# A change to a kernel

A Trainium2 kernel in raw Bass. Each change is traced through the code before it is run; then its result is given, and at the end why.

## The inputs

From the reference program:

~~~python
D_MODEL = 2048
BATCH = 1
SEQ = 256
DEPTH = 1
GLA_HEADS = 4
GLA_DK = (D_MODEL // 2) // GLA_HEADS
GLA_DV = D_MODEL // GLA_HEADS
GLA_GATE_RANK = 16
GLA_GATE_NORMALIZER = 16.0
GLA_CHUNK = 64
MLA_HEADS = 16
MLA_Q_RANK = D_MODEL // 4
MLA_KV_RANK = 512
MLA_NOPE = 128
MLA_ROPE = 64
MLA_V = 128
ROPE_THETA = 10000.0
Q_BLOCK = 128
FFN_HIDDEN = ((8 * D_MODEL // 3 + 255) // 256) * 256
NORM_EPS = 1e-6
N_MOD = 6
IN_WIDTHS = (GLA_HEADS * GLA_DK, GLA_HEADS * GLA_DK, GLA_HEADS * GLA_DV, GLA_HEADS * GLA_DV,
             GLA_GATE_RANK, MLA_Q_RANK, MLA_KV_RANK, MLA_ROPE, D_MODEL, D_MODEL)
IN_TOTAL = sum(IN_WIDTHS)
DEPTH_2 = 2
HEAD_DIM = 128
RET_HEADS = 6
RET_W = RET_HEADS * HEAD_DIM
RET_CHUNK = 128
DIFF_HEADS = 4
DIFF_QK = HEAD_DIM // 2
DIFF_W = DIFF_HEADS * HEAD_DIM
LRU_W = 768
LRU_BLOCKS = 8
LRU_BW = LRU_W // LRU_BLOCKS
CONV_W = 4
LRU_C = 8.0
D_MIX = RET_W + DIFF_W + LRU_W
D_IN = sum(SPLIT_SIZES)
EPS = 1e-6
_drawn_inputs = setup_inputs
def setup_inputs(seed=0):
    out = dict(first_inputs(seed))
    for name, value in second_inputs(seed + 1).items():
        if name != "x":
            out[name + "_2"] = value
    return out
def setup_inputs(seed=0):
    import zlib
    import numpy as np
    out = dict(_drawn_inputs(seed))
    spreads = {}
    factors = {'norm_mix_g': 5.543,
     'gla_onorm_g': 8.0,
     'mla_q_norm_g': 8.0,
     'mla_kv_norm_g': 8.0,
     'norm_ffn_g': 4.69,
     'lru_ba_2': 49.81,
     'lru_bx_2': 25.188}
    for name, (base, spread) in spreads.items():
        noise = np.random.default_rng([zlib.crc32(name.encode()), seed]).standard_normal(out[name].shape)
        drawn = base * np.exp(spread * noise) if base else spread * noise
        out[name] = __import__('jax').numpy.asarray(drawn.astype(out[name].dtype))
    for name, factor in factors.items():
        out[name] = (out[name] * factor).astype(out[name].dtype)
    return out
~~~

## The kernel

This version passes the check below. Parts that the changes do not touch are left out, as marked.

~~~python
import math
from contextlib import ExitStack
from typing import NamedTuple
import numpy as np
import concourse.bass as bass
from concourse import mybir
F32 = mybir.dt.float32
F32R = mybir.dt.float32r
I32 = mybir.dt.int32
ACT = mybir.ActivationFunctionType
ALU = mybir.AluOpType
AX_X = mybir.AxisListType.X
P = 128
S = 256
D = 2048
KD = D // P
# ... lines 17 to 36 left out
def two_pi_parts():
    parts, rest = [], 2.0 * math.pi
# ... lines 39 to 81 left out
    def wait_ge(self, sem, v):
        if v > self.met.get(sem.name, 0):
            self.eng.wait_ge(sem, v)
            self.met[sem.name] = v
# ... lines 86 to 90 left out
    def then_inc(self, sem, v):
        self.counts[sem.name] = self.counts.get(sem.name, 0) + v
    def wait_ge(self, sem, v):
        pass
# ... lines 95 to 111 left out
LOOK = 3
MSCALE = float(192) ** -0.5
GROUPS = ((0, 4), (1, 5), (2, 6), (3, 7), (12, 13), (14, 15), (16, 17), (18, 19), (8, 9), (10, 11), (20, 21), (22, 23))
OUT_OF = {b: (g, h) for g, blocks in enumerate(GROUPS) for h, b in enumerate(blocks)}
HALVES = [("xo", 3), ("w2", 0, 3), ("w2", 1, 3)]
BORDERS = [("fg", 0), ("rvg", 1, 0), ("q", 0, 0)]
GLA_AV = ("gla", 63)
GLA_ORDER = [(lv, half) for lv in range(8) for half in range(2)]
# ... lines 120 to 130 left out
def make_jobs(I):
# ... lines 132 to 136 left out
    def gemm(kind, args, src, K, N, stat, turned=False, kn=2, order=None, k0=0, adds=None):
        order = order or tuple(range(k0, k0 + K, kn))
        job = {"kind": kind, "args": args, "name": (kind, *args), "K": K, "N": N, "stat": stat, "turned": turned, "kn": kn, "order": order,
               "adds": adds, "no": len(jobs),
               "chunks": [{"gemm": True, "kn": kn, "first": False, "N": N * kn // 2, "src": src(k)} for k in order]}
# ... lines 142 to 215 left out
    for job, ci in units + [(job, ci) for job in quarters[3][:6] for ci in range(len(job["chunks"]))]:
        job["chunks"][ci]["first"] = True
    more = [(job, ci) for job in adas[4:10] for ci in range(KD)]
# ... lines 219 to 225 left out
    for job, ci in rest:
# ... lines 227 to 237 left out
def make_chunks(units):
    chunks, last, loads = [], {}, {}
    n_w = n_ada = 0
    for n, (job, ci) in enumerate(units):
# ... lines 242 to 244 left out
        c.update(job=job, ci=ci, n=n, slot=s, here=16 * loads[s], before=last.get(s))
# ... lines 246 to 254 left out
def stage_steps(sid):
    kind, args = sid[0], sid[1:]
    def step(*parts, need=()):
        return (list(parts), list(need))
# ... lines 259 to 282 left out
    if kind == "gla":
        steps = [step(("gla_z", (), 0), ("gla_sc", (8, 0), 1), need=[("evac", "q", 1), ("evac", "k", 1)]), step(("gla_sc", (8, 1), 1))]
        steps += [step(("gla_sum", (p,), 1), need=[("gk", 5)]) for p in range(4)]
        steps += [step(("gla_diff", GLA_ORDER[0], 0)), step(("gla_exp", GLA_ORDER[0], 0))]
        for i, x in enumerate(GLA_ORDER):
            ahead = GLA_ORDER[i + 1:i + 2]
            steps += [step(("gla_qk", x, 0), *[("gla_diff", y, 0) for y in ahead]), step(*[("gla_exp", y, 0) for y in ahead]), step(("gla_sc", x, 1))]
        for h in range(4):
            for t in range(2):
                turn = [("gla_og", (4 * h + 2 * t - 6,), 1)] if 2 * h + t in (3, 4, 5, 6) else []
                steps += [step(("gla_av", (h, t), 1), *turn, need=[("evac", "v", 0), ("evac", "g", h)])]
        return steps + [step(("gla_og", (k,), 1)) for k in range(8, KD, 2)]
# ... lines 295 to 299 left out
        before = [("pair", p - 1, 7)] if p else []
        turned = [("pair", p - 1, 9)] if p else []
        return [step(("pr_rope", (p,), 0), ("pr_qn", (p,), 1), need=before), idle, step(("pr_kn", (p,), 1)), step(("pr_rr", (p,), 1)),
                step(("pr_sc", (p, 0), 1), need=turned), step(("pr_sc", (p, 1), 1)), step(("pr_nrm", (p, 0), 0)), step(("pr_nrm", (p, 1), 0)),
                idle, step(("pr_pt", (p,), 2), need=[("pair", p - 1, 11)] if p else []), idle, step(("pr_av", (p,), 1), need=[("evac", "gb", 3)] if p >= 4 else [])]
    if kind == "mt":
# ... lines 306 to 314 stand in the diff
    if kind == "fx":
        (j,) = args
        return [idle, idle, step(("fx_T", (j, 0), 1)), step(("fx_T", (j, 1), 1))]
    if kind == "hx":
        (j,) = args
# ... lines 320 to 338 left out
    if kind == "ret":
        l, which = args
        steps = []
# ... lines 342 to 349 left out
    if kind == "diff":
        (l,) = args
        steps = []
# ... lines 353 to 357 left out
    if kind == "lend":
# ... lines 359 to 361 left out
        steps = []
# ... lines 363 to 368 left out
def make_timeline(jobs, units, chunks):
# ... lines 370 to 375 left out
    def step():
        for a in list(active):
            sid, i, steps = a
            parts, need = steps[i]
            if any(x not in done for x in need):
                continue
            for name, args, n in parts:
                got = []
                for _ in range(n):
                    b = rank[0] % 4
                    rank[0] += 1
                    got.append(Use(b, bank_n[b]))
                    bank_n[b] += 1
                uses[(name, *args)] = got
                line.append((name, args))
            done.add((*sid, i))
            a[1] += 1
            if a[1] == len(steps):
                done.add(sid)
                active.remove(a)
                if sid[0] == "adaf":
                    launch("fnorm", sid[1])
                if sid == ("fnorm", 3):
                    launch("tables")
                if sid[0] == "lx" and sid[2] == 1:
                    launch("lru", sid[1])
                if sid[0] == "lfirst":
                    done.add(("layer", 0))
                    launch("lres")
                if sid[0] == "lend" and sid[1] == 0:
                    done.add(("layer", 1))
# ... lines 407 to 412 left out
    def stat_need(job, k):
# ... lines 414 to 430 left out
        if s == "h1":
# ... lines 432 to 438 left out
    weights_at, prep = [0], 0
    for c in chunks:
        weights_at.append(weights_at[-1] + c["gemm"])
    late = {1, 2, 3}
    launch("start")
    for n, (job, ci) in enumerate(units):
        if job["name"] in BORDERS and ci == 0:
# ... lines 446 to 452 stand in the diff
            if not c["gemm"] and c["ci"] == 0:
                was = j["seq"] - (2 if j["seq"] < 4 else 1)
                if was in late:
                    late.remove(was)
                    launch("adaf", was)
                if was >= 0:
                    until(("adaf", was) if was < 4 else ("ada", was))
            line.append(("prep", (prep,)))
            if not c["gemm"] and c["ci"] == KD - 1 and j["seq"] >= 4:
                launch("ada", j["seq"])
            prep += 1
# ... lines 464 to 466 left out
        if job["kind"] == "ada" and ci == KD - 1 and job["seq"] in late:
            late.remove(job["seq"])
            launch("adaf", job["seq"])
        if job["kind"] != "ada":
            kind, args = job["kind"], job["args"]
            if ci == 0:
# ... lines 473 to 528 left out
def program(nc, ctx, I, CST, LVL, MSK, out):
    def sem(name):
        return ctx.enter_context(nc.semaphore(name))
    def sems(name, n):
        return [sem(f"{name}{i}") for i in range(n)]
    jobs, units = make_jobs(I)
    chunks = make_chunks(units)
    line, uses = make_timeline(jobs, units, chunks)
    job_of = {job["name"]: job for job in jobs}
    d_raw = sems("d_raw", NFIRST)
# ... lines 539 to 545 stand in the diff
    tp_full, tp_act, tp_dve = sems("tp_full", 4), sems("tp_act", 4), sems("tp_dve", 4)
    act_self, dve_self = sem("act_self"), sem("dve_self")
    ss_done, pow_in, pow_out = sem("ss_done"), sem("pow_in"), sem("pow_out")
    h_hi, h_lo, xn_done, d_fp = sem("h_hi"), sem("h_lo"), sem("xn_done"), sem("d_fp")
    ang_done, sin_done, cos_done, lam_sum, lam_exp, lam_done, clam_ln, clam_done = (
        sem(n) for n in ("ang_done", "sin_done", "cos_done", "lam_sum", "lam_exp", "lam_done", "clam_ln", "clam_done"))
    pgt_one, gk_ln_done, loga_done, krs_done, gla_diff_done, gla_exp_done, gla_qk_done, gla_zero = (
        sem(n) for n in ("pgt_one", "gk_ln_done", "loga_done", "krs_done", "gla_diff_done", "gla_exp_done", "gla_qk_done", "gla_zero"))
    rr_done, sx_max, sx_exp, sx_norm, m_done, x2_done, xnf_done = (
        sem(n) for n in ("rr_done", "sx_max", "sx_exp", "sx_norm", "m_done", "x2_done", "xnf_done"))
    x3_done, x3g_done, x_done, rs_done, x_add, diag_done = (
        sem(n) for n in ("x3_done", "x3g_done", "x_done", "rs_done", "x_add", "diag_done"))
    lx_pad, xc_done, lru_exp, lru_tanh, lru_sum, lru_sqrt, scan_done = (
        sem(n) for n in ("lx_pad", "xc_done", "lru_exp", "lru_tanh", "lru_sum", "lru_sqrt", "scan_done"))
    mxg_hi, mxg_lo, rope_done, ret_scale, ret_gate = (sem(n) for n in ("mxg_hi", "mxg_lo", "rope_done", "ret_scale", "ret_gate"))
    df_max, df_exp, df_mix, krt_zero, dk_zero = (sem(n) for n in ("df_max", "df_exp", "df_mix", "krt_zero", "dk_zero"))
    values, counts = {}, {}
    counting = [True]
    def note(sem_, *name):
        if counting[0]:
            values[name] = counts[sem_.name]
    def at(*name):
        return values.get(name, 1) if counting[0] else values[name]
# ... lines 569 to 592 left out
    HH, HL = H2[:, :, 0, :], H2[:, :, 1, :]
    x_off = used[0]
    X = take("xs", [2, D])
    cst = take("cst", [NCST])
    gcol = take("gcol", [256])
    modc = take("modc", [4, KD])
# ... lines 599 to 603 left out
    stat = take("stat", [800])
# ... lines 605 to 615 left out
    def scol(n, *name):
        if name not in scols:
            a = sum(m for _, m in scols.values())
            assert a + n <= 800
            scols[name] = (a, n)
        a, n = scols[name]
        return stat[:, a:a + n]
# ... lines 623 to 662 left out
    XN, GFB, XQ = w1("xn", 0, [2, D]), w1("gfb", 76, [D]), w1("xq", 68, [2, 512])
    AH, AL = w1("ah", 0, [24, S], F32R), w1("al", 24, [24, S], F32R)
    SL, hraw2 = [w1(f"sl{i}", 56 + 4 * i, [2, 512]) for i in range(2)], w1("hraw2", 64, [2, 2, S])
# ... lines 666 to 699 left out
    def first_use(*name):
        return uses[name][0]
# ... lines 702 to 726 left out
    def pe_program(e):
# ... lines 728 to 732 left out
        def empty(u):
            w.wait_ge(tp_act[u.b], at0("tpa", u.b, u.r - 1))
            w.wait_ge(tp_dve[u.b], at0("tpd", u.b, u.r - 1))
            return TP[u.b]
        def taken_act(u):
            w.wait_ge(tp_act[u.b], at("tpa", *u))
        def taken_dve(u):
            w.wait_ge(tp_dve[u.b], at("tpd", *u))
# ... lines 741 to 744 left out
        def quad(bk, src, n=2):
# ... lines 746 to 751 left out
        def rows(us):
            (u,) = us
            w.wait_ge(d_first, at("first"))
# ... lines 755 to 757 left out
        def ada_mod(us, seq):
            (u,) = us
            bk = empty(u)
            w.wait_ge(d_first, at("first"))
# ... lines 762 to 765 left out
        def ada_out(us, seq, h):
# ... lines 767 to 770 left out
                mm(bk[:, :], ones, a, True, True).then_inc(tp_full[u.b], 1)
                return
            for n in range(4):
                last = mm(bk[:, n:n + 1], a[:, n * P:(n + 1) * P], ones[:, 0:1], True, True)
            last.then_inc(tp_full[u.b], 1)
# ... lines 776 to 782 stand in the diff
            (u,) = us
            w.wait_ge(xn_done, 2)
            bk = empty(u)
            quad(bk, lambda a, t: X[:, t, (2 * pair + a) * P:(2 * pair + a + 1) * P]).then_inc(tp_full[u.b], 1)
        def gk_la(us, t):
# ... lines 788 to 869 left out
        def pr_sc(us, p, h):
# ... lines 871 to 873 left out
            for part in ("pr_qn", "pr_kn", "pr_rr"):
                taken_act(first_use(part, p))
            taken_act(first_use("gk_krt"))
# ... lines 877 to 888 left out
        def pr_av(us, p):
            (u,) = us
            bk, kv = empty(u), KV[p % 2]
            for h in range(2):
                c0 = h * S
                taken_act(uses["pr_pt", p][h])
# ... lines 895 to 897 left out
        def mt_T(us, j, h):
            (u,) = us
            bk = empty(u)
            w.wait_ge(m_done, 2 * j + 2)
            quad(bk, lambda a, t: M[:, j, t, (2 * h + a) * P:(2 * h + a + 1) * P]).then_inc(tp_full[u.b], 1)
# ... lines 903 to 909 stand in the diff
            bk = empty(u)
            result_dve("fu", j)
            quad(bk, lambda a, t: SL[j % 2][:, t, (2 * h + a) * P:(2 * h + a + 1) * P]).then_inc(tp_full[u.b], 1)
        def x_T(u, pair):
            bk = empty(u)
            quad(bk, lambda a, t: X[:, t, (2 * pair + a) * P:(2 * pair + a + 1) * P]).then_inc(tp_full[u.b], 1)
# ... lines 916 to 921 left out
        def le_y(us):
            for j, u in enumerate(us):
                w.wait_ge(x_add, at("x_add", 0, j))
                mm(empty(u)[:, :], ident, X[:, 1, j * 512:(j + 1) * 512], True, False)
# ... lines 926 to 985 left out
        def df_S(us, l, h, c):
            (u,) = us
            bk, rows = empty(u), slice(0, P) if h < 2 else slice(64 * c, 64 * c + 64)
# ... lines 989 to 991 left out
            for t in range(2):
                c0, n = (0, P) if t == 0 else (P, S)
                last = mm(bk[:, c0:c0 + n], DQT[rows, h, t * P:(t + 1) * P], DKT[c if h < 2 else 0][rows, h, 0:n], True, True)
# ... lines 995 to 1002 left out
        def df_V(us, l, h):
            (u,) = us
            bk, vc = empty(u), slice(h * P, (h + 1) * P)
            taken_act(first_use("df_T", l, h))
# ... lines 1007 to 1009 left out
            mm(bk[:, P:S], DPT[:, S:384], DV[:, 1, vc], False, True).then_inc(tp_full[u.b], 1)
        def df_X(us, l, h):
            (u,) = us
            bk, vc = empty(u), slice(h * P, (h + 1) * P)
            taken_dve(first_use("df_V", l, h))
# ... lines 1015 to 1020 stand in the diff
                return HH[:, k, :], HL[:, k, :]
            if s in ("h0", "h1"):
                u = first_use("hx_T" if s == "h0" else "le_T", k // 2)
                taken_act(u)
                taken_dve(u)
                return HH[:, k, :], HL[:, k, :]
            if s == "og":
                u, (hi, lo), i = first_use("gla_og", k // 2 * 2), (OGH, OGL), k
            elif s in ("lq", "lk"):
                u, (hi, lo), i = first_use("lat_T", s[1], k // 2 * 2), LAT[s[1]], k
            elif s == "ot":
                u, (hi, lo), i = first_use("pr_av", k // 2), OT[k // 8], k % 8
            elif s == "mt":
                u, (hi, lo), i = first_use("mt_T", k // 4, k % 4 // 2), MT[k // 8], k % 8
            elif s == "a":
# ... lines 1036 to 1043 left out
            taken_act(u)
            taken_dve(u)
            return hi[:, i, :], lo[:, i, :]
        def unit(us, n):
            c = chunks[n]
            job, ci = c["job"], c["ci"]
# ... lines 1050 to 1093 left out
        parts = dict(rows=rows, warm=warm, ada_mod=ada_mod, ada_out=ada_out, fn_T=fn_T, gk_la=gk_la, gk_kr=gk_kr, gk_krt=gk_krt,
# ... lines 1095 to 1100 left out
    def act_program(e):
        w = Once(e)
        def fn(o, i, f, scale=1.0, bias=None, accum=None):
            kw = {"scale": scale}
            if bias is not None:
                kw["bias"] = bias
            if accum is not None:
                kw["accum_out"] = accum
            return e.activation(o, i, f, **kw)
        def copy(o, i, scale=None):
            return fn(o, i, ACT.Copy) if scale is None else fn(o, i, ACT.Identity, scale=scale)
        def full(u):
            w.wait_ge(tp_full[u.b], u.r + 1)
            return TP[u.b]
# ... lines 1115 to 1117 left out
        def own():
            n_self[0] += 1
            return n_self[0]
# ... lines 1121 to 1126 left out
        def first_loads():
            e.dma_start(cst[:, P:], CST[:, P:]).then_inc(d_first, 16)
            def rows(dst, r0, ap, n, width=P):
# ... lines 1130 to 1155 left out
        def gains():
            u = first_use("rows")
            w.wait_ge(tp_act[u.b], at("tpa", *u))
        def rows(us):
            (u,) = us
            bk = full(u)
            copy(gcol[:, 0:NR1], bk[:, 0:NR1]).then_inc(tp_act[u.b], 1)
            copy(gcol[0:BW, NR1:NR1 + NR2], bk[0:BW, 128:128 + NR2]).then_inc(tp_act[u.b], 1)
            note(tp_act[u.b], "tpa", *u)
        def x_sq(us):
            ss = scol(2, "x_ss")
            w.wait_ge(d_x, 32)
            fn(xsq[:, :], X[:, 0, :], ACT.Square, accum=ss[:, 0:1]).then_inc(act_self, 1)
            w.wait_ge(act_self, own())
            fn(xsq[:, :], X[:, 1, :], ACT.Square, accum=ss[:, 1:2]).then_inc(ss_done, 1)
            note(ss_done, "ss", "x_ss")
        def x_norm(us, t):
            w.wait_ge(pow_out, at("pow", "x"))
            fn(X[:, t, :], X[:, t, :], ACT.Identity, scale=scol(2, "x_rs")[:, t:t + 1]).then_inc(xn_done, 1)
        def prep(us, n):
            c = chunks[n]
# ... lines 1177 to 1182 left out
            copy(WHI[:, slot, :, 0:N], raw_at(c, plain=True)[:, :, 0:N]).then_inc(hi_done, 1)
        def ada_out(us, seq, h):
# ... lines 1185 to 1188 left out
            bk = full(u)
            if v == 3:
                copy(modc[:, 2, 4 * jb:4 * jb + 4], bk[:, 0:4]).then_inc(tp_act[u.b], 1)
            else:
                copy((GM if v == 2 else GF)[:, jb * 512:(jb + 1) * 512], bk[:, :]).then_inc(tp_act[u.b], 1)
# ... lines 1194 to 1200 stand in the diff
                fn(hr[:, s, n, :], bk[:, n * S:(n + 1) * S], ACT.Identity, scale=modc[:, scale, k + n:k + n + 1],
                   bias=modc[:, shift, k + n:k + n + 1]).then_inc(tp_act[u.b], 1)
            note(tp_act[u.b], "tpa", *u)
        def norm_hi(u, pair, hr, was):
            w.wait_ge(tp_act[u.b], at("tpa", *u))
            copy(HH[:, 2 * pair:2 * pair + 2, :], hr[:, pair % 2, :, :]).then_inc(h_hi, 1)
            note(h_hi, "h", was, pair)
        def fn_mod(us, pair):
            m = first_use("ada_mod", pair // 2)
            w.wait_ge(tp_dve[m.b], at("tpd", *m))
            norm_T(first_use("fn_T", pair), pair, hraw, 1, 0, "h")
        def fn_hi(us, pair):
            norm_hi(first_use("fn_T", pair), pair, hraw, "h")
        def t_sin(us):
            w.wait_ge(ang_done, 1)
            fn(SIN[:, :, :], ang[:, :, :], ACT.Sin).then_inc(sin_done, 1)
            fn(nrnd[:, :, :], ang[:, :, :], ACT.Sin, scale=0.5).then_inc(sin_done, 1)
# ... lines 1218 to 1221 left out
        def t_cexp(us):
# ... lines 1223 to 1225 left out
            fn(clam[0:BW, 0, :], clam[0:BW, 0, :], ACT.Exp, scale=-1.0).then_inc(act_self, 1)
            clam_exp[0] = own()
        def t_cln(us):
            w.wait_ge(act_self, clam_exp[0])
            fn(clam[0:BW, 0, :], clam[0:BW, 0, :], ACT.Ln, bias=cst[0:BW, C_UNIT:C_UNIT + 1]).then_inc(clam_ln, 1)
        gk_exp = []
        def gk_la(us, t):
            for n, u in enumerate(us):
# ... lines 1234 to 1237 left out
                w.wait_ge(tp_act[u.b], at("tpa", *u))
                fn(la, la, ACT.Exp, scale=-1.0).then_inc(act_self, 1)
                gk_exp.append(own())
        def gk_ln(us, t):
            w.wait_ge(act_self, gk_exp[-1])
            fn(LOGA[:, t, :], LOGA[:, t, :], ACT.Ln, bias=unit_col).then_inc(gk_ln_done, 1)
        def gk_kr(us):
            (u,) = us
            copy(GKR[:, :, :], tok_pairs(full(u)[:, 0:P])).then_inc(tp_act[u.b], 1)
            note(tp_act[u.b], "tpa", *u)
        def gk_krt(us):
# ... lines 1249 to 1251 left out
            for h in range(2):
                r = slice(64 * h, 64 * h + 64)
                copy(KRT[h][r, :], bk[r, 0:S]).then_inc(tp_act[u.b], 1)
# ... lines 1255 to 1289 left out
        def hi_pair(u, hi, k, scales):
            bk = full(u)
            for n in range(2):
                copy(hi[:, k + n, :], bk[:, n * S:(n + 1) * S], scale=scales[n]).then_inc(tp_act[u.b], 1)
# ... lines 1294 to 1298 left out
        def lat_T(us, name, k):
            u = first_use("gla_av", 3, 1)
            w.wait_ge(tp_dve[u.b], at("tpd", *u))
            w.wait_ge(krs_done, at("krs"))
            hi_pair(us[0], LAT[name][0], k, [gc((G_QN if name == "q" else G_KVN) + k + n) for n in range(2)])
        def pr_qn(us, p):
# ... lines 1305 to 1308 left out
            copy(QNT[:, :, :], tok_pairs(bk[:, :])).then_inc(tp_act[u.b], 1)
            note(tp_act[u.b], "tpa", *u)
        def pr_kn(us, p):
            (u,) = us
            copy(KNT[:, :, :], tok_pairs(full(u)[:, :])).then_inc(tp_act[u.b], 1)
            note(tp_act[u.b], "tpa", *u)
        def pr_rr(us, p):
            (u,) = us
            copy(QRT[:, :], full(u)[:, 0:S]).then_inc(tp_act[u.b], 1)
            note(tp_act[u.b], "tpa", *u)
        def pr_sc(us, p, h):
            nm, sm = scol(2, "pr_nm", p, h), scol(2, "pr_sm", p, h)
            w.wait_ge(sx_max, at("sx_max", p, h))
            for n in range(2):
                fn(SX[h][:, CUT[n]], SX[h][:, CUT[n]], ACT.Exp, bias=nm[:, n:n + 1], scale=MSCALE, accum=sm[:, n:n + 1]).then_inc(sx_exp, 1)
            note(sx_exp, "sx_exp", p, h)
        def pr_pt(us, p):
            for h, u in enumerate(us):
# ... lines 1327 to 1329 left out
                copy(PT[h][:, :], bk[:, 0:384]).then_inc(tp_act[u.b], 1)
                note(tp_act[u.b], "tpa", *u)
        def pr_av(us, p):
            (u,) = us
            copy(OT[p // 4][0][:, 2 * p % 8:2 * p % 8 + 2, :], tok_pairs(full(u)[:, :])).then_inc(tp_act[u.b], 1)
            note(tp_act[u.b], "tpa", *u)
        def mt_T(us, j, h):
            (u,) = us
# ... lines 1338 to 1351 stand in the diff
            bk = full(u)
            if j >= 6:
                w.wait_ge(mm_done, job_of["dn", 0, 3]["chunks"][-1]["w"] + 1)
            copy(AH[:, k:k + 2, :], tok_pairs(bk[:, :])).then_inc(tp_act[u.b], 1)
            note(tp_act[u.b], "tpa", *u)
        def hx_T(us, pair):
            w.wait_ge(d_fp, 1)
            hi_pair(us[0], HH, 2 * pair, [cact[:, 1, 2 * pair + n:2 * pair + n + 1] for n in range(2)])
        def le_T(us, pair):
            hi_pair(us[0], HH, 2 * pair, [gc(G_PRE + 16 + 2 * pair + n) for n in range(2)])
        def lf_sq(us, j):
            ss = scol(8, "lf_ss")
            for t in range(2):
# ... lines 1365 to 1367 left out
                fn(XQ[:, t, :], X[:, t, j * 512:(j + 1) * 512], ACT.Square, accum=ss[:, 4 * t + j:4 * t + j + 1]).then_inc(ss_done, 1)
                note(ss_done, "ss", "lf_sq", j, t)
        def lf_x(us, j):
            w.wait_ge(pow_out, at("pow", "lf"))
            w.wait_ge(ss_done, at("ss", "lf_sq", j, 1))
            for t in range(2):
                x = X[:, t, j * 512:(j + 1) * 512]
                copy(x, x, scale=scol(2, "lf_rs")[:, t:t + 1]).then_inc(x_done, 1)
            note(x_done, "x_done", j)
        yj_last = [0]
        def le_sq(us, j):
            ss = scol(8, "le_ss")
            w.wait_ge(x_add, at("x_add", 0, j))
            for n in range(2):
# ... lines 1382 to 1385 left out
                fn(YJ[:, :], X[:, n, j * 512:(j + 1) * 512], ACT.Square, accum=ss[:, 4 * n + j:4 * n + j + 1]).then_inc(ss_done, 1)
                note(ss_done, "ss", "le_sq", j, n)
                yj_last[0] = at("ss", "le_sq", j, n)
        def le_y(us):
            for j, u in enumerate(us):
                copy(X[:, 1, j * 512:(j + 1) * 512], full(u)[:, :]).then_inc(tp_act[u.b], 1)
                note(tp_act[u.b], "tpa", *u)
        def row_scale(l):
            if l == 0:
                w.wait_ge(rs_done, 1)
            else:
                w.wait_ge(pow_out, at("pow", "ls", 1))
# ... lines 1398 to 1416 left out
        def lru_e(us, l, hb):
# ... lines 1418 to 1423 left out
            for m in range(4):
                ci = 8 * l + m0 + m
                fn(LA[0:BW, m, :], LXT[0:BW, m0 + m, 0:S], ACT.Exp, scale=clam[0:BW, 0, ci:ci + 1]).then_inc(lru_exp, 1)
            note(lru_exp, "lru_exp", l, hb)
        def lru_a(us, l, hb):
            m0 = 4 * hb
            w.wait_ge(lru_exp, at("lru_exp", l, hb))
            for m in range(4):
                ci = 8 * l + m0 + m
# ... lines 1433 to 1497 left out
        def evac(us, no):
# ... lines 1499 to 1572 left out
            elif kind in ("lx", "lg", "dq", "dk", "rqk"):
# ... lines 1574 to 1582 left out
                for n in range(2):
                    fn(st[:, n, 0:N], ps[n][:, 0:N], ACT.Silu if kind == "lg" else ACT.Identity, scale=rs[:, n:n + 1]).then_inc(gp_act[g], 1)
            elif kind in ("dv", "dg"):
                rs = row_scale(args[0])
                w.wait_ge(scan_done, at("scan", args[0], 1))
                for n in range(2):
                    fn((DV if kind == "dv" else DG)[:, n, :], ps[n][:, :], ACT.Identity if kind == "dv" else ACT.Silu,
                       scale=rs[:, n:n + 1]).then_inc(gp_act[g], 1)
            elif kind == "rvg":
                l, j = args
                rs = row_scale(l)
                for dst, f, a in ((RV, ACT.Identity, 0), (RG, ACT.Silu, 768)):
                    c0, c1 = max(a, 512 * j), min(a + 768, 512 * j + 512)
                    for n in range(2 if c0 < c1 else 0):
                        fn(dst[:, n, c0 - a:c1 - a], ps[n][:, c0 - 512 * j:c1 - 512 * j], f, scale=rs[:, n:n + 1]).then_inc(gp_act[g], 1)
            elif kind == "w2":
# ... lines 1599 to 1603 left out
                for n in range(2):
                    if n:
                        w.wait_ge(mm_done, job["chunks"][-1]["w"] + 1)
# ... lines 1607 to 1612 left out
        def after_dve(job):
            kind, args = job["kind"], job["args"]
            if kind == "xo":
                ss = scol(8, "xo_ss")
                for n in range(2):
                    w.wait_ge(x2_done, 2 * args[0] + n + 1)
                    if args[0] or n:
                        w.wait_ge(ss_done, at("ss", "xo", args[0] - 1 + n, 1 - n))
                    fn(XJ[:, :], X[:, n, args[0] * 512:(args[0] + 1) * 512], ACT.Square,
                       accum=ss[:, 4 * n + args[0]:4 * n + args[0] + 1]).then_inc(ss_done, 1)
                    note(ss_done, "ss", "xo", args[0], n)
            if kind == "dn" and args[0] == 1:
                ss, j = scol(8, "dn_ss"), args[1]
                for n in range(2):
                    w.wait_ge(x3_done, at("x3", 1, j) - 1 + n)
                    if j or n:
# ... lines 1629 to 1635 stand in the diff
                     rt_V=rt_V, rt_T=rt_T, df_S=df_S, df_T=df_T, df_V=df_V, df_X=df_X, evac=evac)
        for name, args in line:
            if name in parts:
                parts[name](uses.get((name, *args)), *args)
    def dve_program(e):
        w = Once(e)
        n_self = [0]
        def tt(o, a, b, op):
            return e.tensor_tensor(o, a, b, op)
        def ts(o, i, s1, s2, op0, op1=None):
            return e.tensor_scalar(o, i, s1, None, op0) if s2 is None else e.tensor_scalar(o, i, s1, s2, op0, op1)
        def stt(o, a, s, b, op0, op1):
            return e.scalar_tensor_tensor(out=o, in0=a, scalar=s, in1=b, op0=op0, op1=op1)
        def own():
            n_self[0] += 1
            return n_self[0]
        def full(u):
            w.wait_ge(tp_full[u.b], u.r + 1)
            return TP[u.b]
        def read(u):
            w.wait_ge(tp_full[u.b], u.r + 1)
        def taken_act(u):
            w.wait_ge(tp_act[u.b], at("tpa", *u))
        def gains():
            taken_act(first_use("rows"))
        def rms(ss, n, name, was):
            ts(scol(ss.shape[1], *name), ss, 1.0 / n, EPS, ALU.mult, ALU.add).then_inc(pow_in, 1)
            note(pow_in, "pow_in", *was)
# ... lines 1664 to 1675 left out
        def prep(us, n):
            c = chunks[n]
            w.wait_ge(d_raw[c["slot"]], c["here"])
            if c["gemm"]:
                slot, N = c["w"] % NW, c["N"]
                w.wait_ge(hi_done, c["w"] + 1)
                tt(WLO[:, slot, :, 0:N], raw_at(c, plain=True)[:, :, 0:N], WHI[:, slot, :, 0:N].bitcast(F32), ALU.subtract).then_inc(lo_done, 1)
                return
            seq, ci = c["job"]["seq"], c["ci"]
# ... lines 1685 to 1691 left out
            if ci == 0:
                ts(a, src, col, None, ALU.mult).then_inc(ada_dve, 1)
            else:
                stt(a, src, col, a, ALU.mult, ALU.add).then_inc(ada_dve, 1)
        def ada_mod(us, seq):
# ... lines 1697 to 1699 left out
            shift, scale = (modc[:, part, 4 * seq:4 * seq + 4] for part in range(2))
            stt(scale, bk[:, 4:8], 1.0, gc(G_AB + KD + 4 * seq, 4), ALU.add, ALU.add).then_inc(dve_self, 1)
            v = own()
            tt(shift, bk[:, 0:4], gc(G_AB + 4 * seq, 4), ALU.add).then_inc(tp_dve[u.b], 1)
            w.wait_ge(dve_self, v)
            tt(scale, scale, gc(G_MIX + 4 * seq, 4), ALU.mult).then_inc(tp_dve[u.b], 1)
            note(tp_dve[u.b], "tpd", *u)
# ... lines 1707 to 1710 left out
        def ada_add(us, seq, h):
# ... lines 1712 to 1714 left out
            tt(a, a, brow[32 * h:32 * h + 1, :], ALU.add).then_inc(ada_sum, 1)
        def ada_out(us, seq, h):
            (u,) = us
            b = GROUPS[seq][h]
            if b // 4 == 4:
                bk, jb = full(u), b % 4
                gains()
                stt(modc[:, 3, 4 * jb:4 * jb + 4], bk[:, 0:4], 1.0, gc(G_FFN + 4 * jb, 4), ALU.add, ALU.mult).then_inc(tp_dve[u.b], 1)
                note(tp_dve[u.b], "tpd", *u)
        def norm_lo(pair, hr, was):
            w.wait_ge(h_hi, at("h", was, pair))
            kt = slice(2 * pair, 2 * pair + 2)
            tt(HL[:, kt, :], hr[:, pair % 2, :, :], HH[:, kt, :].bitcast(F32), ALU.subtract).then_inc(h_lo, 1)
        def fn_lo(us, pair):
            norm_lo(pair, hraw, "h")
        def t_ang(us):
            w.wait_ge(d_tab, 96)
            e.tensor_copy(posf[:, :], posi[:, :]).then_inc(dve_self, 1)
            w.wait_ge(dve_self, own())
            for t in range(2):
                ts(ang[:, t, 0:32], cst[:, C_INVF:C_INVF + 32], posf[:, t:t + 1], None, ALU.mult).then_inc(dve_self, 1)
                own()
                ts(ang[:, t, 32:128], cst[:, C_INVF + 32:C_INVF + 128], posf[:, 2 + t:3 + t], None, ALU.mult).then_inc(dve_self, 1)
                v = own()
            w.wait_ge(dve_self, v)
            ts(nrnd[:, :, :], ang[:, :, :], INV_TWO_PI, MAGIC, ALU.mult, ALU.add).then_inc(dve_self, 1)
            w.wait_ge(dve_self, own())
            ts(nrnd[:, :, :], nrnd[:, :, :], MAGIC, None, ALU.subtract).then_inc(dve_self, 1)
            w.wait_ge(dve_self, own())
        def t_sin(us):
            for part in two_pi_parts():
                stt(ang[:, :, :], nrnd[:, :, :], -part, ang[:, :, :], ALU.mult, ALU.add).then_inc(dve_self, 1)
                w.wait_ge(dve_self, own())
            ts(ang[:, :, :], ang[:, :, :], PI_F, -PI_F, ALU.min, ALU.max).then_inc(ang_done, 1)
        def t_cos(us):
# ... lines 1750 to 1752 left out
            ts(COS[:, :, :], COS[:, :, :], 1.0, None, ALU.add).then_inc(cos_done, 1)
# ... lines 1754 to 1756 left out
        def t_lam(us, l):
            w.wait_ge(d_tab, 96)
            for n in range(2):
                e.tensor_tensor_reduce(out=junk[l][:, n, :], in0=lamv[:, l, 2 * n, :], in1=lamv[:, l, 2 * n + 1, :], scale=1.0, scalar=0.0,
                                       op0=ALU.mult, op1=ALU.add, accum_out=lamc[:, l, n:n + 1]).then_inc(lam_sum, 1)
        def t_lfin(us, l):
# ... lines 1763 to 1765 left out
            tt(lamc[:, l, 4:5], lamc[:, l, 3:4], lamc[:, l, 2:3], ALU.subtract).then_inc(dve_self, 1)
            w.wait_ge(dve_self, own())
            ts(lamc[:, l, 5:6], lamc[:, l, 4:5], -lam_init, None, ALU.add).then_inc(lam_done, 1)
            ts(lamc[:, l, 6:7], gc(G_SUB + l), 1.0 - lam_init, None, ALU.mult).then_inc(lam_done, 1)
            note(lam_done, "lam", l)
        def t_cfin(us):
            w.wait_ge(clam_ln, 1)
            gains()
            stt(clam[0:BW, 1, :], gr(R_LAM, 16), 0.0, clam[0:BW, 0, :], ALU.min, ALU.subtract).then_inc(dve_self, 1)
            w.wait_ge(dve_self, own())
            ts(clam[0:BW, 2, :], clam[0:BW, 1, :], -8.0, None, ALU.mult).then_inc(clam_done, 1)
            ts(clam[0:BW, 0, :], clam[0:BW, 1, :], 8.0, None, ALU.mult).then_inc(clam_done, 1)
# ... lines 1778 to 1892 left out
        def pr_rope(us, p):
# ... lines 1894 to 1909 left out
            tt(RR[:, :, :, 0:32], RR[:, :, :, 0:32], RB[:, :, :, 0:32], ALU.subtract).then_inc(rr_done, 1)
            tt(RR[:, :, :, 32:64], RR[:, :, :, 32:64], RB[:, :, :, 32:64], ALU.add).then_inc(rr_done, 1)
            note(rr_done, "rr", p)
        def masked_max(u, sx, scale, name, *who):
            mx, nm = scol(2, name + "_mx", *who), scol(2, name + "_nm", *who)
            w.wait_ge(d_first, at("first"))
            tt(sx[:, :], full(u)[:, 0:384], cst[:, C_MB:C_MB + 384], ALU.add).then_inc(tp_dve[u.b], 1)
            note(tp_dve[u.b], "tpd", *u)
            w.wait_ge(tp_dve[u.b], at("tpd", *u))
# ... lines 1919 to 1928 left out
        def pr_nrm(us, p, h):
# ... lines 1930 to 1933 left out
            for n in range(2):
                ts(SX[h][:, CUT[n]], SX[h][:, CUT[n]], rc[:, n:n + 1], None, ALU.mult).then_inc(sx_norm, 1)
            note(sx_norm, "sx_norm", p, h)
        def pr_av(us, p):
            (u,) = us
            kt = slice(2 * p % 8, 2 * p % 8 + 2)
            lo_of(u, OT[p // 4][1][:, kt, :], OT[p // 4][0][:, kt, :], tok_pairs(full(u)[:, :]))
        def mt_T(us, j, h):
            (u,) = us
            k = 4 * j + 2 * h
            kt = slice(k % 8, k % 8 + 2)
            lo_of(u, MT[k // 8][1][:, kt, :], MT[k // 8][0][:, kt, :], tok_pairs(full(u)[:, :]))
        def fx_T(us, j, h):
            (u,) = us
            k = 4 * (j % 6) + 2 * h
            if j >= 6:
                w.wait_ge(mm_done, job_of["dn", 0, 3]["chunks"][-1]["w"] + 1)
            lo_of(u, AL[:, k:k + 2, :], AH[:, k:k + 2, :], tok_pairs(full(u)[:, :]))
        def f_rn(us):
            w.wait_ge(ss_done, at("ss", "xo", 3, 1))
            row_sums(scol(8, "xo_ss"), ("f_rs",), ("f",))
# ... lines 1955 to 1964 stand in the diff
        def le_T(us, pair):
            lo_pair(us[0], HH, HL, 2 * pair, [gc(G_PRE + 16 + 2 * pair + n) for n in range(2)])
        def lf_rn(us):
            w.wait_ge(ss_done, at("ss", "dn", 3, 1))
            row_sums(scol(8, "dn_ss"), ("lf_rs",), ("lf",))
        def lf_g(us, j):
            w.wait_ge(d_gfb, 16)
            cj = slice(j * 512, (j + 1) * 512)
            read(first_use("hx_T", 2 * j + 1))
            for t in range(2):
                w.wait_ge(ss_done, at("ss", "dn", j, t))
                tt(X[:, t, cj], X[:, t, cj], GFB[:, cj], ALU.mult).then_inc(x3g_done, 1)
            note(x3g_done, "x3g", j)
        def ls_rn(us, l):
# ... lines 1979 to 1982 left out
            ss, sq, r = scol(2, "rows", "ls", 0), scol(2, "lf_r2"), scol(2, "lf_rs")
            w.wait_ge(pow_out, at("pow", "lf"))
# ... lines 1985 to 1994 left out
        def ls_rs(us):
            w.wait_ge(pow_out, at("pow", "ls", 0))
            tt(scol(2, "rs", 0), scol(2, "rs", 0), scol(2, "lf_rs"), ALU.mult).then_inc(rs_done, 1)
        def lx_T(us, l, half):
            if l == 0:
                w.wait_ge(rs_done, 1)
            else:
                w.wait_ge(pow_out, at("pow", "ls", 1))
            e.memset(LXT[0:BW, 4 * half:4 * half + 4, 0:3], 0.0).then_inc(lx_pad, 1)
        def lx_conv(us, l, b):
# ... lines 2005 to 2009 left out
            ts(xc, lx[:, 0:S], taps[0], gr(R_CB + 8 * l + b), ALU.mult, ALU.add).then_inc(dve_self, 1)
            for j in range(1, 4):
                w.wait_ge(dve_self, own())
                stt(xc, lx[:, j:j + S], taps[j], xc, ALU.mult, ALU.add).then_inc(dve_self if j < 3 else xc_done, 1)
# ... lines 2014 to 2262 left out
        parts = dict(x_ss=x_ss, prep=prep, ada_mod=ada_mod, ada_add=ada_add, ada_out=ada_out, fn_lo=fn_lo, t_ang=t_ang, t_sin=t_sin,
                     t_cos=t_cos, t_lam=t_lam, t_lfin=t_lfin, t_cfin=t_cfin, gk_la=gk_la, gk_sub=gk_sub, gk_rope=gk_rope, gla_z=gla_z, gla_diff=gla_diff, gla_qk=gla_qk,
                     gla_sc=gla_sc, gla_av=gla_av, gla_og=gla_og, lat_T=lat_T, pr_rope=pr_rope, pr_sc=pr_sc, pr_nrm=pr_nrm, pr_av=pr_av, mt_T=mt_T,
                     f_rn=f_rn, f_sc=f_sc, f_hi=f_hi, fx_T=fx_T, hx_T=hx_T, le_T=le_T, lf_rn=lf_rn, lf_g=lf_g, ls_rn=ls_rn, ls_rs=ls_rs, lx_T=lx_T, lx_conv=lx_conv, lru_e=lru_e, lru_a=lru_a,
# ... lines 2267 to 2271 left out
    def pool_program(e):
# ... lines 2273 to 2279 left out
        def prep(us, n):
# ... lines 2281 to 2310 left out
        def f_rn(us):
            power(scol(2, "f_rs"), "f")
        def f_gfb(us):
# ... lines 2314 to 2346 left out
        parts = dict(prep=prep, x_ss=x_ss, gla_loads=gla_loads, gk_krt=gk_krt, rp_T=rp_T, gla_av=gla_av, f_rn=f_rn, f_gfb=f_gfb, lf_rn=lf_rn, ls_rn=ls_rn, lru_b=lru_b, rt_n=rt_n, df_V=df_V,
# ... lines 2348 to 2394 left out
~~~

## The check

Each version is built for the chip and then run in the instruction-level simulator with its race detector on. The run must end, and the outputs must be finite and agree with the reference within bounds. A version can fail by a data race, a semaphore race, a deadlock, NaN or inf, wrong values, a read of memory that it has not written, or a refusal by the build. The simulator fills memory that was never written with NaN and refuses most reads of bytes that still belong to an earlier tile.

## Change 1, to the kernel above

~~~diff
--- before.py
+++ after.py
@@ -306,9 +306,9 @@
         (j,) = args
         return [idle, idle, idle, step(("mt_T", (j, 0), 1)), step(("mt_T", (j, 1), 1))]
     if kind == "ffn":
-        steps = [step(("f_rn", (), 0), ("warm", ("hf", 0), 1), *[("f_sc", (n,), 0) for n in range(4)], ("f_T", (0,), 1))]
+        steps = [step(("f_rn", (), 0), ("warm", ("hf", 0), 1), *[("f_sc", (n,), 0) for n in range(3)], ("f_T", (0,), 1))]
         for pair in range(8):
-            more = [("f_sc", (n,), 0) for n in (pair + 3, pair + 4) if pair in (1, 3)] + ([("f_gfb", (), 0)] if pair == 7 else [])
+            more = [("f_sc", (pair + 3,), 0)] if pair < 5 else [("f_gfb", (), 0)] if pair == 7 else []
             ahead = [("f_T", (pair + 1,), 1)] if pair < 7 else []
             steps += [step(("f_hi", (pair,), 0), *ahead, *more)]
         return steps
@@ -446,7 +446,8 @@
             for k in job["order"][0:2]:
                 for kk in range(job["kn"]):
                     until(*stat_need(job, k + kk))
-        ahead = weights_at[n] + LOOK
+        held = job["name"] in HALVES and ci == len(job["chunks"]) - 1
+        ahead = weights_at[n] + LOOK - held
         while prep < len(chunks) and (prep <= n + LOOK if n < KD - 1 else prep <= n or weights_at[prep] <= ahead):
             c = chunks[prep]
             j = c["job"]
@@ -539,7 +540,7 @@
     d_c, d_x, d_first, d_lvl, d_gk, d_wa, d_tab = (
         sem(n) for n in ("d_c", "d_x", "d_first", "d_lvl", "d_gk", "d_wa", "d_tab"))
     d_rowl, d_xr, d_gfb, d_gp, d_out = sem("d_rowl"), sems("d_xr", 2), sem("d_gfb"), sem("d_gp"), sem("d_out")
-    d_xg = sem("d_xg")
+    d_xg, xnf_act = sem("d_xg"), sem("xnf_act")
     hi_done, lo_done, mm_done, mm_half, ada_dve = (sem(n) for n in ("hi_done", "lo_done", "mm_done", "mm_half", "ada_dve"))
     ada_sum = sem("ada_sum")
     gp_act, gp_dve = sems("gp_act", 2), sems("gp_dve", 2)
@@ -776,7 +777,7 @@
         def warm(us, stat, j):
             (u,) = us
             bk = empty(u)
-            for n in range(4 if stat == "h1" else 8):
+            for n in range(8):
                 last = mm(bk[:, 0:S], ident, cst[:, C_ID:C_ID + S], True, True)
             last.then_inc(tp_full[u.b], 1)
         def fn_T(us, pair):
@@ -903,7 +904,8 @@
         def f_T(us, pair):
             (u,) = us
             bk = empty(u)
-            w.wait_ge(xnf_done, 2 * pair + 2)
+            w.wait_ge(xnf_done, pair + 1)
+            w.wait_ge(xnf_act, pair + 1)
             quad(bk, lambda a, t: XN[:, t, (2 * pair + a) * P:(2 * pair + a + 1) * P]).then_inc(tp_full[u.b], 1)
         def fx_T(us, j, h):
             (u,) = us
@@ -1015,6 +1017,11 @@
             quad(bk, lambda a, t: DG[:, t, vc], 1).then_inc(tp_full[u.b], 1)
         def stationary(job, k):
             s = job["stat"]
+            if s == "hf" and k < 2:
+                u = first_use("f_T", 0)
+                taken_act(u)
+                taken_dve(u)
+                return HH[:, k, :], HL[:, k, :]
             if s in ("h", "hf"):
                 w.wait_ge(h_hi, at("h", s, k // 2))
                 w.wait_ge(h_lo, at("h", s, k // 2))
@@ -1194,7 +1201,10 @@
             note(tp_act[u.b], "tpa", *u)
         def norm_T(u, pair, hr, scale, shift, was):
             bk, k, s = full(u), 2 * pair, pair % 2
-            if pair >= 2:
+            if (was, pair) == ("hf", 2):
+                first = first_use("f_T", 0)
+                w.wait_ge(tp_dve[first.b], at("tpd", *first))
+            elif pair >= 2:
                 w.wait_ge(h_hi, at("h", was, pair - 2))
                 w.wait_ge(h_lo, at("h", was, pair - 2))
             for n in range(2):
@@ -1338,14 +1348,27 @@
             k = 4 * j + 2 * h
             copy(MT[k // 8][0][:, k % 8:k % 8 + 2, :], tok_pairs(full(u)[:, :])).then_inc(tp_act[u.b], 1)
             note(tp_act[u.b], "tpa", *u)
+        def f_sc(us, pair):
+            w.wait_ge(pow_out, at("pow", "f"))
+            w.wait_ge(x2_done, 8)
+            cp = slice(pair * S, (pair + 1) * S)
+            fn(XN[:, 1, cp], X[:, 1, cp], ACT.Identity, scale=scol(2, "f_rs")[:, 1:2]).then_inc(xnf_act, 1)
         def f_T(us, pair):
             j = pair // 2
             scale, shift = first_use("ada_out", *OUT_OF[16 + j]), first_use("ada_out", *OUT_OF[12 + j])
             w.wait_ge(tp_dve[scale.b], at("tpd", *scale))
             w.wait_ge(tp_act[shift.b], at("tpa", *shift))
-            norm_T(us[0], pair, hraw2, 3, 2, "hf")
+            if pair:
+                norm_T(us[0], pair, hraw2, 3, 2, "hf")
         def f_hi(us, pair):
-            norm_hi(first_use("f_T", pair), pair, hraw2, "hf")
+            if pair:
+                norm_hi(first_use("f_T", pair), pair, hraw2, "hf")
+                return
+            u = first_use("f_T", 0)
+            bk = full(u)
+            for n in range(2):
+                fn(HH[:, n, :], bk[:, n * S:(n + 1) * S], ACT.Identity, scale=modc[:, 3, n:n + 1], bias=modc[:, 2, n:n + 1]).then_inc(tp_act[u.b], 1)
+            note(tp_act[u.b], "tpa", *u)
         def fx_T(us, j, h):
             (u,) = us
             k = 4 * (j % 6) + 2 * h
@@ -1629,7 +1652,7 @@
                         w.wait_ge(ss_done, at("ss", "dn", j - 1 + n, 1 - n))
                     fn(X3J[:, :], X[:, n, j * 512:(j + 1) * 512], ACT.Square, accum=ss[:, 4 * n + j:4 * n + j + 1]).then_inc(ss_done, 1)
                     note(ss_done, "ss", "dn", j, n)
-        parts = dict(rows=rows, x_sq=x_sq, x_norm=x_norm, prep=prep, ada_out=ada_out, fn_mod=fn_mod, fn_hi=fn_hi, t_sin=t_sin,
+        parts = dict(rows=rows, f_sc=f_sc, x_sq=x_sq, x_norm=x_norm, prep=prep, ada_out=ada_out, fn_mod=fn_mod, fn_hi=fn_hi, t_sin=t_sin,
                      t_lexp=t_lexp, t_cexp=t_cexp, t_cln=t_cln, gk_la=gk_la, gk_ln=gk_ln, gk_kr=gk_kr, gk_krt=gk_krt, gla_sum=gla_sum, gla_exp=gla_exp,
                      gla_av=gla_av, gla_og=gla_og, lat_T=lat_T, pr_qn=pr_qn, pr_kn=pr_kn, pr_rr=pr_rr, pr_sc=pr_sc, pr_pt=pr_pt, pr_av=pr_av, mt_T=mt_T, f_T=f_T, fx_T=fx_T,
                      f_hi=f_hi, hx_T=hx_T, le_T=le_T, lf_sq=lf_sq, lf_x=lf_x, le_sq=le_sq, le_y=le_y, lx_T=lx_T, lru_g=lru_g, lru_e=lru_e, lru_a=lru_a, lru_b=lru_b, lg_T=lg_T, rp_T=rp_T,
@@ -1955,10 +1978,21 @@
         def f_sc(us, pair):
             w.wait_ge(pow_out, at("pow", "f"))
             cp = slice(pair * S, (pair + 1) * S)
-            for t in range(2):
-                ts(XN[:, t, cp], X[:, t, cp], scol(2, "f_rs")[:, t:t + 1], None, ALU.mult).then_inc(xnf_done, 1)
+            ts(XN[:, 0, cp], X[:, 0, cp], scol(2, "f_rs")[:, 0:1], None, ALU.mult).then_inc(xnf_done, 1)
         def f_hi(us, pair):
-            norm_lo(pair, hraw2, "hf")
+            if pair:
+                norm_lo(pair, hraw2, "hf")
+                return
+            u = first_use("f_T", 0)
+            taken_act(first_use("ada_out", *OUT_OF[12]))
+            bk = full(u)
+            for n in range(2):
+                ts(hraw2[:, 0, n, :], bk[:, n * S:(n + 1) * S], modc[:, 3, n:n + 1], modc[:, 2, n:n + 1], ALU.mult, ALU.add).then_inc(dve_self, 1)
+                v = own()
+            w.wait_ge(dve_self, v)
+            taken_act(u)
+            tt(HL[:, 0:2, :], hraw2[:, 0, :, :], HH[:, 0:2, :].bitcast(F32), ALU.subtract).then_inc(tp_dve[u.b], 1)
+            note(tp_dve[u.b], "tpd", *u)
         def hx_T(us, pair):
             w.wait_ge(d_fp, 1)
             lo_pair(us[0], HH, HL, 2 * pair, [cact[:, 1, 2 * pair + n:2 * pair + n + 1] for n in range(2)])
~~~

### Trace

1. Hunks in order.
 - `stage_steps`, "ffn": three `f_sc` parts precede `f_T(0)` instead of four. After that there is one per pair, for pairs 0 to 4.
 - Prep loop: `ahead` loses 1 at the last chunk of the `HALVES` jobs.
 - New semaphore `xnf_act`.
 - `warm`: eight matmuls for every stat.
 - PE `f_T`: waits `xnf_done` pair+1 and `xnf_act` pair+1.
 - `stationary`: "hf" with k < 2 waits on the bank of `f_T(0)` through tp_act and tp_dve.
 - `norm_T`: ("hf", 2) waits tp_dve of `f_T(0)`.
 - ACT: new `f_sc` writes XN[:,1]. `f_T(0)` no longer computes, and `f_hi(0)` writes HH[:,0:2] straight from PSUM.
 - ACT parts: `f_sc` registered.
 - DVE: `f_sc` writes only XN[:,0]. `f_hi(0)` reads PSUM into hraw2[:,0], then writes HL[:,0:2].

2. Do the `f_sc` parts cover all eight pairs? The first step gives n = 0, 1, 2. `(pair + 3,)` for pair 0..4 gives 3, 4, 5, 6, 7. That is eight, each once. `f_T(pair+1)` is listed in the step of `pair`: at pair 0 it needs `f_sc(1)`, at pair 3 `f_sc(4)` (listed at pair 1), at pair 6 `f_sc(7)` (listed at pair 4). Every producer stands earlier in the line, so no cycle arises here.

3. Prep look-ahead. With `held` true, `ahead = weights_at[n] + 2`. The chunk n itself still satisfies `weights_at[prep] <= ahead`, so a matmul's own weights are still prepared before its unit. The change delays one prep only.

4. `warm` with eight matmuls writes bk[:, 0:S] from `ident` and `cst`, into a bank already cleared by `empty(u)`. Only the last increments tp_full, once, as before. This closes at `last.then_inc(tp_full[u.b], 1)`.

5. XN. For pair 0, DVE writes XN[:,0,0:256] with xnf_done reaching 1, and ACT writes XN[:,1,0:256] with xnf_act reaching 1. PE waits for both at 1. For pair 7 both are 8. Each semaphore has one incrementing engine. ACT reads f_rs after `w.wait_ge(pow_out, at("pow", "f"))` and X[:,1] after `w.wait_ge(x2_done, 8)`. Four xo blocks of two rows match the 8, as `2 * args[0] + n + 1` shows. ACT Identity with a [P,1] scale is a form already used by `x_norm`. The earlier occupants of the XN bytes are in lines left out.

6. Counts of h_hi and h_lo for "hf". Pair 0 no longer increments either: ACT returns before that only for pair 0, and so does DVE. Pairs 1 to 7 increment both once. `note(h_hi, "h", was, pair)` supplies the value that is also waited for on h_lo, and both fall by one together, so they agree. The readers of ("h","hf",0) were `stationary` at k = 0, 1 and `norm_T` at pair 2. Both have new branches in front. Pair 3 waits for pair 1, which is still noted.

7. hraw2 slot 0. DVE now writes it for pair 0, and ACT writes it for pair 2. Pair 2 waits `tp_dve[first.b]` at the noted value, which comes from the HL subtraction, the last reader. The DVE subtraction waits `dve_self` for v, the second of the two increments, which satisfies the requirement for a semaphore on a same-engine read after write.

8. modc in DVE `f_hi(0)`. Shift column 2 is written by ACT in `ada_out` of block 12, and `taken_act(first_use("ada_out", *OUT_OF[12]))` covers it. Scale column 3 is written by DVE itself for block 16, with a tp_dve increment. No direct wait on it appears in `f_hi(0)`. On the path, ACT `f_T` waits that tp_dve, but DVE reads before its wait on ACT. The PE's later `empty` of that bank waits the same tp_dve, and tp_full then reaches DVE, which orders it through PE if the bank was reused before `f_T(0)`. With four banks in rotation and the block belonging to the earlier ada work, that reuse happens.

9. The PSUM bank of `f_T(0)`: who reads it, and when? Call it bank b, use r. PE fills 512 columns, four 128-column transposes over 128 partitions, and increments tp_full to r + 1.
 ACT `f_hi(0)`: `bk = full(u)`, then two activations reading `bk[:, 0:256]` and `bk[:, 256:512]`, each incrementing tp_act.
 DVE `f_hi(0)`: `taken_act(first_use("ada_out", ...))`, which concerns another use, then `bk = full(u)`, then two `ts` reading `bk[:, 0:256]` and `bk[:, 256:512]`. Only afterwards come `w.wait_ge(dve_self, v)` and `taken_act(u)`.
 Both engines are therefore released by the same tp_full value r + 1.

10. Does any line order the two pairs of reads? ACT before DVE would need `taken_act(u)` ahead of the first `ts`, and it stands behind both. DVE before ACT would need a tp_dve or dve_self wait in ACT's `f_hi(0)`, and none is there. ACT's waits in `f_T(0)` are on the ada_out uses, finished long before. Each engine takes all 128 partitions, so every quadrant is shared, and all 2 KiB of the bank.

11. Is a read beside a read harmless? The Trainium skill's PSUM page says no: any pairing of two different engines among TensorE, ScalarE and VectorE on one bank and quadrant raises `PSUM_COLLISION`, ScalarE read with VectorE read included, even at disjoint columns, and the colliding readers mostly get wrong data. Before this change only ACT read this bank: `norm_T` read it, while `norm_lo` took hraw2 and HH from SBUF. The change creates the second reader. In the printed code of other two-engine banks, such as `mt_T`, the DVE result needs the ACT copy as operand, so ACT's copy must come first; the body of `lo_of` is left out.

12. Remaining places. The bank's next filler waits tp_act and tp_dve of use r through `empty`, and both are now noted in `f_hi(0)`. `at0` itself is left out. HH and HL for k = 0, 1 are guarded by `taken_act(u)` and `taken_dve(u)` in `stationary`. The DVE operands are SBUF pointers and one PSUM input, which is legal.

13. Weighing. Step counts, semaphore values, SBUF hand-overs and operand legality hold in the printed lines. The remaining fault is the unordered ACT and DVE access to the bank of `f_T(0)`: both are started by one tp_full value and nothing separates them. Values would stay correct if reads did not collide, so what decides is whether the detector counts two reads of one bank as a conflict. The forecast is a PSUM bank conflict reported as a data race, with some doubt on that point.

Verdict before the run: it fails with a data race (chance of passing: 37 in 100).

### Result

The version failed with a data race.

~~~text
PsumBankConflict: PSUM bank conflict (core 0): Activation READ(tp3) and the earlier DVE READ(tp3) both use PSUM bank 7, partitions 0-31, and nothing orders them: the earlier instruction is DVE instruction #934 and engine Activation is only synchronized with DVE instructions through #930.
Prior Instruction I-23591 : DVE TensorScalarPtr out=[dt.float32@hraw2_143_set+256:[[1024, 128], [1, 256]]] in=[dt.float32@tp3_set+256:[[512, 128], [1, 256]], dt.float32@modc_56_set+49:[[64, 128], [1, 1]], dt.float32@modc_56_set+33:[[64, 128], [1, 1]]] op0=AluOpType.mult reverse0=False op1=AluOpType.add reverse1=False apply_transpose=False is_tensor_scalar_addr=False is_scalar_tensor_tensor=False is_tensor_tensor_scan=False negate_second_output=False  update:S[dve_self]++1
Current Instruction I-18912 : ACT Activation wait:S[tp_full3]>=37 out=[dt.float32r@h2_52_set:[[8192, 128], [1, 256]]] in=[dt.float32@tp3_set:[[512, 128], [1, 256]], dt.float32@modc_56_set+32:[[64, 128], [1, 1]], dt.float32@modc_56_set+48:[[64, 128], [1, 1]], 0] func=ActivationFunctionType.Identity  update:S[tp_act3]++1
~~~

## Trying a fix

Steps 9 to 11 found this. The message's TensorScalarPtr #934 is the second `ts` of DVE `f_hi(0)`, while the Activation waiting `tp_full3` >= 37 is ACT's first read. ACT knows DVE only through #930. A repair that keeps both engines' reads of the bank must order both pairs; moving `taken_act(u)` forward does so.

~~~diff
--- before.py
+++ after.py
@@ -1986,4 +1986,5 @@
             u = first_use("f_T", 0)
             taken_act(first_use("ada_out", *OUT_OF[12]))
+            taken_act(u)
             bk = full(u)
             for n in range(2):
@@ -1991,5 +1992,4 @@
                 v = own()
             w.wait_ge(dve_self, v)
-            taken_act(u)
             tt(HL[:, 0:2, :], hraw2[:, 0, :, :], HH[:, 0:2, :].bitcast(F32), ALU.subtract).then_inc(tp_dve[u.b], 1)
             note(tp_dve[u.b], "tpd", *u)
~~~

DVE now touches the bank only after both ACT reads have counted on `tp_act`, and `empty` holds the next filler until DVE is done. ACT's `f_hi(0)` waits for nothing from DVE's `f_hi(0)`, so no cycle forms, and no count changes. ACT's earlier wait for the scale column now reaches DVE too. The remaining risk is the new ACT writer of `XN[:, 1]`, whose bytes' earlier users stand in left-out lines. Chance of passing: 83 in 100.

The patched version passed the check.

The run passed. It confirms that ACT's two reads before DVE's first are enough for this check; the patched version was not run on a chip. The moved `taken_act(u)` cures the fault, since `tp_act` rises as each ACT read completes. It gives up the overlap of DVE's two `ts` with ACT's reads, and keeps the rest of the change. The printed lines show no other place to mend.

## Why change 1 failed

Rule: the Trainium skill's PSUM page counts any two of TensorE, ScalarE and VectorE on one bank and quadrant at the same time as a collision, reads against reads and disjoint columns included. Before the change ACT alone read the bank in this use of it, through `norm_T`, and `norm_lo` worked from SBUF.

A chip would be harmed if the reads overlap: the skill measured `PSUM_COLLISION` and mostly wrong data for that pairing. Whether they overlap on a chip was not run.

The trace in hindsight. The forecast was right. Steps 9 and 10 decided it, and step 11 supplied the rule.

Step 3's "delays one prep only" depends on the left-out unit order, since chunks that are not gemm add 0 to `weights_at`. Step 6 has the early return the wrong way round: in both `f_hi` parts the `return` stands under `if pair:`, so pairs 1 to 7 return after `norm_hi` or `norm_lo`, and pair 0 goes on to the new code. Its counts still hold. Its list of the readers of ("h", "hf", 0) also leaves out DVE's `norm_lo` at pair 0, which waited `h_hi` for that value; the new branch replaces that wait too. Step 8's "that reuse happens" is a guess about banks, and the message does not bear on it. The patched version does not need it: ACT waits for the scale column in `f_T` before its reads, and DVE now waits for those reads before it uses the column. Step 5 leaves the earlier occupants of XN open, and step 11 leaves `lo_of` open; the passing run reported no fault at either.

The failing run settles the doubt of step 13: two reads of one bank do count as a conflict. The reported pair touches different columns of the bank, as step 11 allowed.

To carry over. When a change brings a second engine to a PSUM bank and quadrant, to read or to write, check that waits, direct or through a third engine, order every access of the one against every access of the other; a shared wait on the producer's semaphore does not order two readers, even at different columns.
